# A change to a kernel

A Trainium2 kernel in raw Bass. Each change is traced through the code before it is run; then its result is given, and at the end why.

## The inputs

From the reference program:

~~~python
D_MODEL = 1024
BATCH = 1
SEQ = 2048
DEPTH = 1
N_MIXERS = 3
NORM_EPS = 1e-6
RW_HEAD = 64
RW_HEADS = D_MODEL // RW_HEAD
RW_WIDTH = RW_HEADS * RW_HEAD
RW_DECAY_RANK = 64
RW_AAA_RANK = 64
RW_VRES_RANK = 32
RW_GN_EPS = 64e-5
SSD_EXPAND = 2
SSD_WIDTH = SSD_EXPAND * D_MODEL
SSD_HEAD = 64
SSD_HEADS = SSD_WIDTH // SSD_HEAD
SSD_GROUPS = 8
SSD_STATE = 128
SSD_CONV = 4
SSD_CHUNK = 128
SSD_CONV_DIM = SSD_WIDTH + 2 * SSD_GROUPS * SSD_STATE
SB_HEAD = 64
SB_HEADS = D_MODEL // SB_HEAD
SB_WIDTH = SB_HEADS * SB_HEAD
SB_BLOCK = 128
SB_SCALE = 1.0 / math.sqrt(SB_HEAD)
MIX_WIDTH = D_MODEL
CONV_WIDTH = MIX_WIDTH // 2
ATTN_HEADS = 8
HEAD_DIM = (MIX_WIDTH - CONV_WIDTH) // ATTN_HEADS
ATTN_WIDTH = ATTN_HEADS * HEAD_DIM
CONV_K = 3
DILATED_CONFIGS = ((128, 1), (512, 4), (2048, 16))
Q_BLOCK = 128
NUM_BUCKETS = 32
MAX_DISTANCE = 1024
EPS = 1e-6
NEG = -1e30
_drawn_inputs = setup_inputs
def setup_inputs(seed=0):
    out = dict(first_inputs(seed))
    for name, value in second_inputs(seed + 1).items():
        if name != "x":
            out[name + "_2"] = value
    return out
def setup_inputs(seed=0):
    import zlib
    import numpy as np
    out = dict(_drawn_inputs(seed))
    spreads = {}
    factors = {'l0_w_up': 4.522,
     'l0_gn_b': 8.0,
     'conv_b_2': 8.0,
     'q_norm_w_2': 8.0,
     'k_norm_w_2': 8.0,
     'rel_bias_2': 3.568}
    for name, (base, spread) in spreads.items():
        noise = np.random.default_rng([zlib.crc32(name.encode()), seed]).standard_normal(out[name].shape)
        drawn = base * np.exp(spread * noise) if base else spread * noise
        out[name] = __import__('jax').numpy.asarray(drawn.astype(out[name].dtype))
    for name, factor in factors.items():
        out[name] = (out[name] * factor).astype(out[name].dtype)
    return out
~~~

## The kernel

This version passes the check below. Parts that the changes do not touch are left out, as marked.

~~~python
import math
from contextlib import ExitStack
import numpy as np
import concourse.bass as bass
from concourse import mybir
F32 = mybir.dt.float32
F16 = mybir.dt.float16
ALU = mybir.AluOpType
ACT = mybir.ActivationFunctionType
AX = mybir.AxisListType
ds = bass.ds
T = 2048
D = 1024
KT = D // 128
HALF = T // 2
HB = HALF // 512
RANK = 64
# ... lines 18 to 21 left out
NVEC = KT * len(VEC_NAMES)
DILATIONS = (1, 4, 16)
# ... lines 24 to 29 left out
HEADS = 8
DH = 64
OROW = HEADS * (DH + 2)
VROW = HEADS * (DH + 1)
class Semaphores:
    def __init__(self, nc, scope):
        self.nc, self.made = nc, []
        scope.callback(self.clear)
    def new(self, name):
        self.made.append(self.nc.alloc_semaphore(name))
# ... lines 40 to 74 left out
def product_parts(w_hi, w_lo, x_hi, x_lo):
    return ((w_hi, x_hi), (w_hi, x_lo), (w_lo, x_hi))
def projection_buffers(nc, c):
    QT = T // 4
    def sb(n, shape, dt=F32):
        return c.enter_context(nc.sbuf_tensor(f"pj_{n}", shape, dt))
# ... lines 81 to 86 left out
    w_lo = sb("w_lo", [128, KT, KT, 128], F32R)
    w_hi = sb("w_hi", [128, KT, KT, 128], F32R)
    out_sb = [sb(f"out{i}", [128, QT]) for i in range(2)]
    scaled = sb("scaled", [128, QT])
    sq = [scaled, out_sb[1]]
    ones, eps = sb("ones", [128, 128]), sb("eps", [128, 1])
    ps = [c.enter_context(nc.psum_tensor(f"pj_ps{i}", [128, QT], F32)) for i in range(2)]
    var = [c.enter_context(nc.psum_tensor(f"pj_var{i}", [128, QT], F32)) for i in range(4)]
    return x_lo, x_hi, x, w, w_lo, w_hi, out_sb, scaled, sq, ones, eps, ps, var
def projection_programs(sems, buffers, src, h, gain, vec, w_in, proj):
    QT = T // 4
    x_lo, x_hi, x, w, w_lo, w_hi, out_sb, scaled, sq, ones, eps, ps, var = buffers
# ... lines 99 to 104 left out
    s_diff, s_x, s_x_hi, s_x_lo, s_w_hi, s_w_lo = (sem(n) for n in ("diff", "x", "x_hi", "x_lo", "w_hi", "w_lo"))
    s_w = sem("w")
# ... lines 107 to 145 left out
    def gpsimd(pool):
        def difference(k, quarter, n):
            t0 = quarter * QT
# ... lines 149 to 184 left out
    def vector(dve, beside):
# ... lines 186 to 190 left out
        def blend(k, quarter, n, column):
            t0 = quarter * QT
# ... lines 193 to 200 left out
        def weights(q, j):
            dve.wait_ge(s_w_hi, q * KT + (j + 1))
            dve.tensor_tensor(w_lo[:, j], w[:], w_hi[:, j], ALU.subtract).then_inc(s_w_lo, 1)
# ... lines 204 to 218 left out
        def first(k):
# ... lines 220 to 236 left out
    def tensor(pe):
        def body(q, r, last):
# ... lines 239 to 244 left out
            for k in range(KT):
                if q == 0 and r == 0:
                    pe.wait_ge(s_x_lo, k + 3)
                parts = product_parts(w_hi[:, j, k, :], w_lo[:, j, k, :], x_hi[e][:, k, :], x_lo[e][:, k, :])
# ... lines 249 to 263 left out
    def scalar(act, beside):
# ... lines 265 to 267 left out
        def square(b, k):
# ... lines 269 to 281 left out
        def weights(q, j):
            act.wait_ge(s_w, q * (16 * KT) + (16 * j + 16))
            act.copy(w_hi[:, j], w[:]).then_inc(s_w_hi, 1)
        def body(q, r, last):
# ... lines 286 to 307 left out
            t0, j = r // KT * QT, r % KT
# ... lines 309 to 349 left out
def low_rank_buffers(nc, c):
    def sb(n, shape, dt=F32):
        return c.enter_context(nc.sbuf_tensor(f"lr_{n}", shape, dt))
    lo_w, here, back = (sb(n, [128, KT, 2 * RANK]) for n in ("lo_w", "here", "back"))
    w_hi, w_lo = ([sb(f"{n}{i}", [128, KT, 2 * RANK], F32R) for i in range(2)] for n in ("w_hi", "w_low"))
# ... lines 355 to 361 left out
    up_ps = [c.enter_context(nc.psum_tensor(f"lr_up{i}", [128, 2, 512], F32)) for i in range(3)]
    down_ps = [c.enter_context(nc.psum_tensor(f"lr_down{i}", [128, 512], F32)) for i in range(2)]
    return (lo_w, here, back, w_hi, w_lo, h_hi, h_lo, up, lo, out, rb, hot, flat, up_ps, down_ps)
def low_rank_programs(sems, buffers, projections, h, vec, w_in, w_up, a_up, proj, rel_bias, onehot, lines):
    NB = T // 512
    lo_w, here, back, w_hi, w_lo, h_hi, h_lo, up, lo, out, rb, hot, flat, up_ps, down_ps = buffers
# ... lines 368 to 374 left out
    s_w_hi, s_w_lo, s_h_hi, s_h_lo = (sem(n) for n in ("w_hi", "w_low", "h_hi", "h_low"))
# ... lines 376 to 442 left out
    def tensor(pe, between):
        def down(b):
            if b >= 2:
                pe.wait_ge(s_lo, 2 * (b - 1))
            for k in range(KT):
                pe.wait_ge(s_h_lo, KT * b + k + 1)
                for i in range(2):
                    parts = product_parts(w_hi[i][:, k, :], w_lo[i][:, k, :], h_hi[b % 2][:, k, i:i + 512],
# ... lines 451 to 480 left out
    def scalar(act, between):
        def low(b):
# ... lines 483 to 578 left out
def projections_to_dense(nc, low_rank, dense, proj, yT, vec, consts, gn_row, basic):
    with ExitStack() as c:
        sems = Semaphores(nc, c)
        space = ExitStack()
        def sb(n, shape, dt=F32):
            return space.enter_context(nc.sbuf_tensor(f"rw_{n}", shape, dt))
# ... lines 585 to 599 left out
        sq, am, bt, rk = (sb(n, tile) for n in ("sq", "am", "bt", "rk"))
# ... lines 601 to 614 left out
        PS = space.enter_context(nc.psum_tensor("rw_ps", [128, 8, 512], F32))
# ... lines 616 to 630 left out
        def bank(b, w):
# ... lines 632 to 647 left out
        TILES = T // 128
# ... lines 649 to 861 left out
        def _(dve):
            def recurrence(dve, beside):
# ... lines 864 to 895 left out
                def a_evict(n, i):
                    kind, jh = i // 2, i % 2
# ... lines 898 to 1019 left out
        def _(pe):
            def recurrence(pe):
# ... lines 1022 to 1182 left out
                def a_products(n, i):
                    src, jh = (bt, kt)[i // 2], i % 2
                    for jj in range(4):
                        for g, ci in ((0, 0), (1, 1), (0, 1), (1, 0)):
                            j = 4 * jh + jj
                            last = pe.matmul(bank(6 - 2 * jh + g, 128)[chunk(ci), jj, :], src[rows(g), j, chunk(ci)],
                                             ar[n.t % 2][rows(g), j, ci, :], start=True, stop=True, skip_group_check=True)
                    n.did(last, "a")
                def step(n, f, b):
# ... lines 1192 to 1219 left out
                    if b:
                        b.need("ysq")
                        b.need("y_sb")
                        b.did(sums_by_head(sq, 4), "var")
# ... lines 1224 to 1285 left out
            dense_tensor(pe, recurrence)
CW = D // 2
CB = CW // 128
def dense_buffers(nc, c, low):
# ... lines 1290 to 1295 stand in the diff
    with ExitStack() as first:
        y_hi, y_lo = (sb(first, n, [128, KT, 512], F32R) for n in ("y_hi", "y_lo"))
        res = [sb(first, f"res{i}", [128, 512]) for i in range(RING)]
        acc, ones = sb(first, "acc", [128, 512]), sb(first, "ones", [128, 128])
        sq = [sb(first, f"sq{i}", [128, 512]) for i in range(2)]
    with ExitStack() as second:
        gc, zu = sb(second, "gc", [128, T]), sb(second, "zu", [128, T + 2])
    with ExitStack() as third:
        first = sb(third, "first_table", [128, HEADS, 256]), sb(third, "first_qk", [128, 2, CB, 512])
    square, root = ([sb(c, f"{n}{i}", [128, HALF]) for i in range(2)] for n in ("square", "root"))
# ... lines 1306 to 1316 stand in the diff
    STEPS = NB * KT
    CONV, ATT = STEPS, STEPS + 4 * CB
# ... lines 1319 to 1325 stand in the diff
    START = {}
    def again(n):
        s, START[n] = spare.pop(0)
        return s
    s_y, s_out = ([again(n) for k in range(KT)] for n in ("y", "out"))
    s_w = [sem(f"w{i}") for i in range(2)]
    s_res = [sem(f"res{i}") for i in range(RING)]
    (s_w_hi, s_w_lo, s_y_hi, s_y_lo, s_y_free, s_mm, s_sum, s_square, s_acc, s_total, s_log, s_inv, s_scaled, s_high,
     s_low) = (sem(n) for n in ("w_hi", "w_lo", "y_hi", "y_lo", "y_free", "mm", "sum", "square", "acc", "total", "log",
                                "inv", "scaled", "high", "low"))
    s_vec, s_zero, s_cmm, s_gc, s_zu, s_tap, s_gb, s_sig, s_sil, s_yc, s_conv = (again(n) for n in (
        "vec", "zero", "cmm", "gc", "zu", "tap", "gb", "sig", "sil", "yc", "conv"))
    s_gain, s_one, s_amm, s_sq, s_raw, s_ms, s_var, s_root, s_back, s_norm, s_zsig, s_gate, s_ones = (again(n) for n in (
        "gain", "one", "amm", "sq", "raw", "ms", "var", "root", "back", "norm", "zsig", "gate", "ones"))
    s_store = [[again("store") for hv in range(2)] for i in range(2)]
    wo_cols, wi_cols = (a.rearrange("(k p) n -> p k n", p=128) for a in (w_out, w_in))
# ... lines 1342 to 1348 stand in the diff
        return slice(512 * b, 512 * b + 512)
    def half(hv, shift=0):
        return slice(HALF * hv + shift, HALF * hv + HALF + shift)
    def y_in(b, k):
# ... lines 1353 to 1357 left out
    def acc_bank(n):
        return PS[:, BANK_OF[n % BANKS], :]
    def var(b):
        return PS[:, 6 + b % 2, :]
    def half_bank(i):
        return PS[:, 2 * i:2 * i + 2, :].rearrange("p b t -> p (b t)")
    def flat(i, hv):
        return out[i][hv][:].rearrange("p a b e -> p (a b e)")[:, 0:HALF]
# ... lines 1366 to 1372 stand in the diff
        if N < ATT:
            g, m = divmod(N - CONV, 4)
            at = ORDER[m] * CW + 128 * g
        else:
            kind, i = divmod(N - ATT, CB)
            if N >= TILES - 2:
                i = CB - 1 - (N - (TILES - 2))
            at = SECTION[kind] * CW + 128 * i
        return wi_cols[:, :, at:at + 128]
# ... lines 1382 to 1385 left out
    def await_tile_read(eng, N):
        if N < CONV:
            eng.wait_ge(s_mm, N + 1)
        elif N < ATT:
            g, m = divmod(N - CONV, 4)
            eng.wait_ge(s_cmm, START["cmm"] + conv_mm(g, m, 1))
        else:
            t, i = divmod(N - ATT, 2)
            eng.wait_ge(s_amm, START["amm"] + att_mm(t, 1 if t >= 6 else i, 1))
    def await_evicted(eng, n):
        if n <= 16:
            eng.wait_ge(s_raw, START["raw"] + n)
        elif n <= 24:
            eng.wait_ge(s_gate, START["gate"] + n - 16)
        else:
            eng.wait_ge(s_raw, START["raw"] + n - 8)
    def last_in_slot(N):
        return max((M for M in range(N) if slot(M) == slot(N)), default=None)
    def sync(sp, before_sync):
        def load_w(N):
            if N >= TILES:
# ... lines 1407 to 1413 stand in the diff
            b, j = n // KT, n % KT
            sp.wait_ge(s_sum, n + 1)
            sp.dma_start(dst_v[:, j, cols(b)], x2(b, j)).then_inc(s_out[j], 16)
            if n + RING < STEPS:
                load_res(n + RING)
        def ahead():
            load_w(0)
# ... lines 1421 to 1424 left out
            load_w(1)
        before_sync(sp, ahead)
        load_w(2)
        for n in range(RING):
            load_res(n)
        y_stored(sp, T // 128)
        for n in range(STEPS):
            load_w(n + 3)
# ... lines 1433 to 1439 left out
        for N in range(CONV + 3, ATT + 3):
            load_w(N)
        for t in range(2 * CB):
            kind, c2 = divmod(t, 2)
            if t == 6:
# ... lines 1445 to 1450 stand in the diff
                skewed = skew[0:HEADS, QB - 1:QB - 1 + 128 * (SKEW - 1)].rearrange("n (p x) -> p n x", x=SKEW - 1)
                sp.dma_start(first[0][:], skewed[:, :, 0:256]).then_inc(s_first, 16)
# ... lines 1453 to 1459 stand in the diff
                        sp.wait_ge(s_norm, START["norm"] + n)
# ... lines 1461 to 1468 stand in the diff
        for k in range(KT):
            sp.wait_ge(s_out[k], START["out"] + 16 * NB)
        for i in range(2):
            for hv in range(2):
                sp.wait_ge(s_store[i][hv], START["store"] + 16 * 2 * CB)
    def gpsimd(pool, before_gpsimd):
        before_gpsimd(pool)
        pool.memset(ones[:], 1.0).then_inc(s_ones, 1)
        pool.memset(eps[:], EPS).then_inc(s_ones, 1)
        for b in range(NB):
            for j in range(1, KT):
# ... lines 1480 to 1483 left out
                pool.tensor_tensor(acc[:], acc[:], sq[n % 2][:], ALU.add).then_inc(s_acc, 1)
        pool.wait_ge(s_mm, STEPS)
        pool.memset(zu[:, 0:1], 0.0).then_inc(s_zero, 1)
        pool.memset(zu[:, T + 1:T + 2], 0.0).then_inc(s_zero, 1)
        for g in range(len(DILATIONS)):
            heads = slice(g * HEADS, (g + 1) * HEADS)
            pool.dma_start(skew[heads].rearrange("n (p x) -> n p x", x=SKEW),
                           lines[heads].unsqueeze(1).to_broadcast([HEADS, 128, SKEW])).then_inc(s_skew, 16)
        for i in range(2):
            for hv in range(2):
                pool.wait_ge(s_store[i][hv], START["store"] + 16 * 6)
                pool.memset(out[i][hv][:, :, :, DH:DH + 1], 1.0).then_inc(s_one, 1)
    def vector(dve, before_vector):
# ... lines 1497 to 1504 stand in the diff
        def add(n):
            b, j = n // KT, n % KT
            dve.wait_ge(s_mm, n + 1)
            dve.wait_ge(s_res[n % RING], 16 * (n // RING + 1))
            dve.tensor_tensor(x2(b, j), acc_bank(n), res[n % RING][:], ALU.add).then_inc(s_sum, 1)
# ... lines 1510 to 1514 left out
        def low(b, k):
            dve.wait_ge(s_high, KT * b + k + 1)
            dve.tensor_tensor(h2_lo[:, k, cols(b)], x2(b, k), h2_hi[:, k, cols(b)],
                              ALU.subtract).then_inc(s_low, 1)
# ... lines 1519 to 1527 left out
        for n in range(STEPS):
# ... lines 1529 to 1536 left out
            if b and 3 <= j < 7:
                low(b - 1, 2 * (j - 3))
                low(b - 1, 2 * (j - 3) + 1)
# ... lines 1540 to 1546 left out
        for k in range(KT):
            low(NB - 1, k)
# ... lines 1549 to 1551 left out
        dve.wait_ge(s_vec, START["vec"] + 16)
        for g in range(CB):
            N = CONV + 4 * g
            def tap(i):
                return vec[:, i, g:g + 1]
            weights(N + 2)
            for hv in range(2):
                dve.wait_ge(s_cmm, START["cmm"] + conv_mm(g, 1, hv))
                dve.wait_ge(s_gc, START["gc"] + 2 * g + hv + 1)
                dve.tensor_tensor(zu[:, half(hv, 1)], half_bank(2 + hv), gc[:, half(hv)],
# ... lines 1562 to 1564 left out
            dve.wait_ge(s_zu, START["zu"] + 2 * g + 2)
            if g:
                dve.wait_ge(s_conv, START["conv"] + 16 * g)
            dve.tensor_scalar(conv[:], zu[:, 0:T], tap(0), tap(3), ALU.mult, ALU.add).then_inc(s_tap, 1)
            for i in (1, 2):
                dve.wait_ge(s_tap, START["tap"] + 3 * g + i)
                dve.scalar_tensor_tensor(conv[:], zu[:, i:T + i], tap(i), conv[:],
                                         ALU.mult, ALU.add).then_inc(s_tap, 1)
            dve.wait_ge(s_tap, START["tap"] + 3 * g + 3)
            for hv in range(2):
                dve.wait_ge(s_cmm, START["cmm"] + conv_mm(g, 2, hv))
                dve.tensor_tensor(conv[:, half(hv)], half_bank(hv), conv[:, half(hv)], ALU.mult).then_inc(s_gb, 1)
# ... lines 1577 to 1579 left out
                dve.tensor_tensor(gc[:, half(hv)], half_bank(2 + hv), gc[:, half(hv)], ALU.mult).then_inc(s_sil, 1)
            dve.wait_ge(s_sil, START["sil"] + 2 * g + 2)
            dve.wait_ge(s_gb, START["gb"] + 2 * g + 2)
            dve.tensor_tensor(conv[:], conv[:], gc[:], ALU.mult).then_inc(s_yc, 1)
        dve.wait_ge(s_gain, START["gain"] + 16)
        dve.tensor_scalar(gain[:, 0:1], gain[:, 0:1], DH ** -0.5, None, ALU.mult).then_inc(s_gain, 1)
        dve.wait_ge(s_gain, START["gain"] + 17)
        for t in range(2 * CB):
# ... lines 1588 to 1597 stand in the diff
                            dve.wait_ge(s_norm, START["norm"] + n - 2)
                        dve.tensor_scalar(root[hv][:], half_bank(2 + hv), 1.0 / DH, EPS,
                                          ALU.mult, ALU.add).then_inc(s_var, 1)
                    if kind == 2:
                        dve.wait_ge(s_amm, START["amm"] + n)
                        dve.wait_ge(s_zsig, START["zsig"] + n - 16)
                        dve.wait_ge(s_store[i][hv], START["store"] + 16 * t)
                        dve.tensor_tensor(flat(i, hv), half_bank(hv), square[hv][:], ALU.mult).then_inc(s_gate, 1)
                if kind < 2:
                    for hv in range(2):
                        n = att_mm(t, i, hv)
                        d = flat(i, hv)
                        dve.wait_ge(s_root, START["root"] + n)
                        dve.reciprocal(root[hv][:], root[hv][:]).then_inc(s_back, 1)
                        dve.wait_ge(s_back, START["back"] + n)
# ... lines 1613 to 1620 stand in the diff
                pe.wait_ge(s_ones, START["ones"] + 2)
            pe.wait_ge(s_acc, (KT - 1) * (b + 1))
            if b >= 2:
                pe.wait_ge(s_scaled, KT * (b - 1))
            pe.matmul(var(b), ones[:], acc[:], start=True, stop=True).then_inc(s_total, 1)
        def channels(i, N, hv, between=None):
            for k in range(KT):
                parts = product_parts(w_hi[:, slot(N), k, :], w_lo[:, slot(N), k, :], h2_hi, h2_lo)
                for m, (wp, hp) in enumerate(parts):
                    for b in range(HB):
                        t0 = HALF * hv + 512 * b
                        last = pe.matmul(PS[:, 2 * i + b, :], wp, hp[:, k, t0:t0 + 512],
                                         start=k == 0 and m == 0, stop=k == KT - 1 and m == len(parts) - 1)
# ... lines 1634 to 1649 stand in the diff
            if n == 2:
                y_scaled(pe)
            pe.wait_ge(s_w_lo, n + 1)
            if n >= BANKS:
                pe.wait_ge(s_sum, n - BANKS + 1)
            for k in range(KT):
                if j == 0:
                    pe.wait_ge(s_y_lo, n + k + 1)
                parts = product_parts(w_hi[:, slot(n), k, :], w_lo[:, slot(n), k, :], y_hi[:, k, :], y_lo[:, k, :])
                for m, (wp, yp) in enumerate(parts):
                    last = pe.matmul(acc_bank(n), wp, yp, start=k == 0 and m == 0,
                                     stop=k == KT - 1 and m == len(parts) - 1)
# ... lines 1662 to 1666 left out
        for g in range(CB):
            for pair in range(2):
                for hv in range(2):
                    for m in (2 * pair, 2 * pair + 1):
                        N = CONV + 4 * g + m
                        if hv == 0:
                            pe.wait_ge(s_w_lo, N + 1)
# ... lines 1674 to 1678 left out
                        else:
                            pe.wait_ge(s_gc if m == 2 else s_zu, START["gc" if m == 2 else "zu"] + 2 * g + hv + 1)
                        between = (lambda: total(NB - 1)) if (g, m, hv) == (0, 0, 0) else None
                        channels(2 * (m % 2) + hv, N, hv, between).then_inc(s_cmm, 1)
        for t in range(2 * CB):
# ... lines 1684 to 1690 stand in the diff
                        pe.wait_ge(s_gb, START["gb"] + 2 * (CB - 1) + hv + 1)
# ... lines 1692 to 1698 stand in the diff
                if kind < 2:
                    for hv in range(2):
                        n = att_mm(t, i, hv)
                        pe.wait_ge(s_sq, START["sq"] + n)
# ... lines 1703 to 1706 left out
                        for b in range(HB):
                            last = pe.matmul(PS[:, 4 + 2 * hv + b, :], headsum, square[hv][:, cols(b)],
                                             start=True, stop=True)
                        last.then_inc(s_ms, 1)
    def scalar(act, before_scalar):
        def weights(N):
            if N >= TILES:
                return
# ... lines 1715 to 1722 stand in the diff
                    act.wait_ge(s_mm, KT * b)
                else:
                    act.wait_ge(s_y_free, (KT - 1) * (b - 1) + k + 1)
            act.wait_ge(s_y[k], START["y"] + 16 * (b + 1))
            act.copy(y_hi[:, k, :], y_in(b, k)).then_inc(s_y_hi, 1)
        def squared(n):
            b, j = n // KT, n % KT
            act.wait_ge(s_sum, n + 1)
            if j == 0:
                act.wait_ge(s_total, b)
                target = acc
            else:
                act.wait_ge(s_acc, (KT - 1) * b + max(j - 2, 0))
                target = sq[n % 2]
            act.activation(target[:], x2(b, j), ACT.Square).then_inc(s_square, 1)
        def inverse_root(b):
            if b == 0:
                act.wait_ge(s_ones, START["ones"] + 2)
            act.wait_ge(s_total, b + 1)
            act.activation(var(b), var(b), ACT.Ln, scale=1.0 / D, bias=eps[:]).then_inc(s_log, 1)
            act.wait_ge(s_log, b + 1)
            act.activation(var(b), var(b), ACT.Exp, scale=-0.5).then_inc(s_inv, 1)
        def high(b, k):
            act.wait_ge(s_scaled, KT * b + k + 1)
            act.copy(h2_hi[:, k, cols(b)], x2(b, k)).then_inc(s_high, 1)
# ... lines 1748 to 1756 left out
        act.dma_start(vec[:], cvec).then_inc(s_vec, 16)
        act.dma_start(gain[:], gains).then_inc(s_gain, 16)
# ... lines 1759 to 1777 left out
        for g in range(CB):
            N = CONV + 4 * g
            weights(N + 2)
            for hv in range(2):
# ... lines 1782 to 1784 left out
                act.copy(gc[:, half(hv)], half_bank(hv)).then_inc(s_gc, 1)
            weights(N + 3)
            weights(N + 4)
            for hv in range(2):
                act.wait_ge(s_zu, START["zu"] + 2 * g + 2)
                act.wait_ge(s_cmm, START["cmm"] + conv_mm(g, 3, hv))
                act.activation(gc[:, half(hv)], half_bank(2 + hv), ACT.Sigmoid).then_inc(s_sig, 1)
                if hv == 0:
                    weights(N + 5)
            act.wait_ge(s_yc, START["yc"] + g + 1)
            act.dma_start(y2[128 * g:128 * g + 128, :], conv[:]).then_inc(s_conv, 16)
        for t in range(2 * CB):
# ... lines 1797 to 1807 stand in the diff
                        if n > 2:
                            act.wait_ge(s_ms, START["ms"] + n - 2)
                        act.activation(square[hv][:], half_bank(hv), ACT.Square).then_inc(s_sq, 1)
                    if kind != 2 and t:
                        act.wait_ge(s_store[i][hv], START["store"] + 16 * t)
                    if kind < 2:
                        act.copy(flat(i, hv), half_bank(hv)).then_inc(s_raw, 1)
                    elif kind == 3:
                        act.wait_ge(s_one, START["one"] + 2 * i + hv + 1)
                        act.copy(out[i][hv][:, :, :, 0:DH],
                                 half_bank(hv).rearrange("p (a b d) -> p a b d", a=4, d=DH)).then_inc(s_raw, 1)
                    else:
                        await_evicted(act, n - 2)
                        act.wait_ge(s_ms, START["ms"] + 16)
                        act.activation(square[hv][:], half_bank(hv), ACT.Sigmoid).then_inc(s_zsig, 1)
                if kind < 2:
# ... lines 1824 to 1831 stand in the diff
    half_b = BUCKETS // 2
    exact = half_b // 2
    out = np.zeros((BUCKETS + 1, len(DILATIONS), SKEW), np.float32)
    for g, dil in enumerate(DILATIONS):
# ... lines 1836 to 1845 left out
def window_steps():
    steps, tiles = [], []
    def residue(g, first, length, part):
# ... lines 1849 to 1851 left out
        if blocks == 1:
            tiles.append((first, dil, QB))
            steps.append((g, 128, 64, first, first, [(0, 128, base)]))
            return
        start, stop = (part * blocks // 2, (part + 1) * blocks // 2) if part is not None else (0, blocks)
        for n in range(start, stop + 1):
            lo, hi = max(0, QB * n - WINDOW_HALF), min(length, QB * (n + 1) - WINDOW_HALF)
            tiles.append((first + dil * lo, dil, hi - lo))
        for n in range(start, stop):
            lo, at = max(0, QB * n - WINDOW_HALF), base + n - start
            sizes = [tiles[at][2], tiles[at + 1][2]]
            parts = [(0, sizes[0], at), (sizes[0], sizes[1], at + 1)]
            steps.append((g, sum(sizes), 64 if n == 0 else 0, first + dil * QB * n, first + dil * lo, parts))
    residue(0, 0, T, 0)
    for g, dil in enumerate(DILATIONS):
# ... lines 1867 to 1871 left out
def window_buffers(nc, c):
    def sb(n, shape, dt=F32):
        return c.enter_context(nc.sbuf_tensor(f"wa_{n}", shape, dt))
# ... lines 1875 to 1880 left out
    ob = [sb(f"ob{i}", [128, HEADS, DH + 2]) for i in range(NO)]
# ... lines 1882 to 1890 left out
def window_programs(sems, buffers, first, qk_dram, v_rows, skew, s_skew, s_first, ident, partial):
    NG = len(DILATIONS)
    STEPS, TILES = window_steps()
    NS = len(STEPS)
    NV, NO = 8, 6
    EARLY = len([t for t, step in enumerate(STEPS[0:8]) if step[4] + step[1] <= 512])
    table, qk, vt, sc, p, pt, ob, qs, ks, S_PS, P_PS, O_PS = buffers
# ... lines 1898 to 1906 left out
    STAGED = [t for t, step in enumerate(STEPS) if step[0] > 0]
    LAST_USE = [max(t for t, step in enumerate(STEPS) if any(n == i for _, _, n in step[5]))
                for i in range(len(TILES))]
    def columns(b):
        return slice(512 * b, 512 * b + 512)
    def quarter_of(t):
        g, w, col, q0, k0, parts = STEPS[t]
        return 3 if g else max(q0 + QB - 1, k0 + w - 1) // 512
    def store(sp, t):
        g, w, col, q0, k0, parts = STEPS[t]
# ... lines 1917 to 1930 left out
        last = max(STAGED)
        eng.wait_ge(s_reduced, 4 * last + 4)
        eng.wait_ge(s_scores, 4 * last + 4)
    def sync(sp, beside):
        def load_qk(b):
            for i in range(2):
                sp.dma_start(qk[i][:, :, columns(b)],
                             qk_dram[i].rearrange("(j p) t -> p j t", p=128)[:, :, columns(b)]).then_inc(s_qk[b], 16)
        for b in range(2):
            for i in (2 * b, 2 * b + 1):
                first, dil, rows = TILES[i]
                sp.dma_start(vt[i][0:rows, :], v_rows[first:first + rows, :]).then_inc(s_vt[i], 16)
            load_qk(b)
        loaded = 4
        for t in range(NS):
            if t in (2, 4):
                load_qk(1 + t // 2)
            while loaded < len(TILES) and loaded <= max(n for _, _, n in STEPS[min(t + 3, NS - 1)][5]):
                first, dil, rows = TILES[loaded]
# ... lines 1950 to 1958 left out
    def gpsimd(pool):
# ... lines 1960 to 1967 left out
        for n, t in enumerate(STAGED):
            g, w, col, q0, k0, parts = STEPS[t]
# ... lines 1970 to 1978 left out
    def vector(dve, beside):
        def reduce(t, n):
            g, w, col, q0, k0, parts = STEPS[t]
# ... lines 1982 to 1999 left out
        def weights(t, n):
            g, w, col, q0, k0, parts = STEPS[t]
            pair = 4 * t + n
            dve.wait_ge(s_turned, pair + 1)
            if pair >= 2:
                dve.wait_ge(s_values, pair - 1)
            if all(rows == 128 for _, rows, _ in parts):
                last = dve.tensor_copy(pt[pair % 2][:, :, 0:len(parts), :], P_PS[pair % 2][:, :, 0:len(parts), :])
            else:
                for k, (_, rows, _) in enumerate(parts):
                    last = dve.tensor_copy(pt[pair % 2][0:rows, :, k, :], P_PS[pair % 2][0:rows, :, k, :])
            last.then_inc(s_weights, 1)
# ... lines 2012 to 2025 left out
    def tensor(pe):
        def scores(t, hf):
            g, w, col, q0, k0, parts = STEPS[t]
# ... lines 2029 to 2049 left out
        def turn(t, n):
            g, w, col, q0, k0, parts = STEPS[t]
# ... lines 2052 to 2060 left out
        def values(t, n):
            g, w, col, q0, k0, parts = STEPS[t]
# ... lines 2063 to 2094 left out
    def scalar(act, beside):
        def exps(t, n):
            g, w, col, q0, k0, parts = STEPS[t]
# ... lines 2098 to 2107 left out
        def copy(t, hf):
            act.wait_ge(s_values, 4 * t + 2 * hf + 2)
            act.copy(ob[t % NO][:, 4 * hf:4 * hf + 4, 0:DH + 1],
                     O_PS[hf][:, 0:4 * (DH + 1)].rearrange("p (h e) -> p h e", e=DH + 1)).then_inc(s_copied, 1)
# ... lines 2112 to 2122 left out
def attention_and_output(nc, window, buffers, partial, z_gate, y_conv, w_out, residual, dst, ident):
    NG, NB, BANKS, RING = len(DILATIONS), T // 512, 6, 3
    with ExitStack() as c:
# ... lines 2126 to 2128 left out
        def sb(n, shape, dt=F32):
            return c.enter_context(nc.sbuf_tensor(f"mo_{n}", shape, dt))
        def sem(n):
            return sems.new(f"mo_{n}")
        later = [[sb(f"{n}{j}", [128, KT, 128], F32R) for j in range(1, KT)] for n in ("w_hi", "w_lo")]
        y1 = [sb(f"{n}1", [128, KT, 512], F32R) for n in ("y_hi", "y_lo")]
# ... lines 2135 to 2137 left out
        res, out = ([sb(f"{n}{i}", [128, 512]) for i in range(RING)] for n in ("res", "out"))
        part = [sb(f"part{i}", [128, 2, NG, HEADS, DH + 2]) for i in range(2)]
        w_hi, w_lo = ([sb(f"{n}0", [128, KT, 128], F32R)] + rest for n, rest in zip(("w_hi", "w_lo"), later))
        y_hi, y_lo = ([sb(f"{n}0", [128, KT, 512], F32R), rest] for n, rest in zip(("y_hi", "y_lo"), y1))
        conv = sb("conv", [128, CB, 512])
# ... lines 2143 to 2146 left out
        ps = [c.enter_context(nc.psum_tensor(f"mo_ps{i}", [128, 512], F32)) for i in range(BANKS)]
        turned = [c.enter_context(nc.psum_tensor(f"mo_turned{i}", [128, CB, 128], F32)) for i in range(2)]
        s_w, s_res, s_out = ([sem(f"{n}{i}") for i in range(k)] for n, k in (("w", 2), ("res", RING), ("out", RING)))
# ... lines 2150 to 2164 left out
        def _(sp):
            def load_w(j):
                if j >= 2:
                    sp.wait_ge(s_w_lo, j - 1)
                sp.dma_start(w[j % 2][:], w_cols[:, :, quarter(j)]).then_inc(s_w[j % 2], 16)
            def load_conv(b):
                if b:
                    sp.wait_ge(s_conv_lo, CB * b)
                sp.dma_start(conv[:], conv_v[:, :, cols(b)]).then_inc(s_conv, 16)
# ... lines 2174 to 2183 left out
            def load_res(n):
                if n < NB * KT:
                    sp.dma_start(res[n % RING][:], res_v[:, n % KT, cols(n // KT)]).then_inc(s_res[n % RING], 16)
# ... lines 2187 to 2210 left out
            for b in range(NB):
                for j in range(KT):
# ... lines 2213 to 2216 left out
                    sp.dma_start(dst_v[:, j, cols(b)], out[n % RING][:]).then_inc(s_out[n % RING], 16)
# ... lines 2218 to 2240 left out
        def _(dve):
            def weights(j):
                dve.wait_ge(s_w_hi, j + 1)
                dve.tensor_tensor(w_lo[j][:], w[j % 2][:], w_hi[j][:], ALU.subtract).then_inc(s_w_lo, 1)
# ... lines 2245 to 2292 left out
            def low(b, i):
# ... lines 2294 to 2373 left out
        def _(pe):
            def products(b, j, ks):
                n = b * KT + j
                for k in ks:
                    parts = product_parts(w_hi[j][:, k, :], w_lo[j][:, k, :], y_hi[b % 2][:, k, :], y_lo[b % 2][:, k, :])
# ... lines 2379 to 2427 left out
            def weights(j):
                act.wait_ge(s_w[j % 2], 16 * (j // 2 + 1))
                act.copy(w_hi[j][:], w[j % 2][:]).then_inc(s_w_hi, 1)
# ... lines 2431 to 2470 left out
def build(nc, xT, vecs, gn_row, consts, w_in, w_up, a_up, w_out, w_in2, cvec, gains, rel_bias, onehot, w_out2, outT,
          dbg=None):
    NG = len(DILATIONS)
# ... lines 2474 to 2476 left out
        return nc.dram_tensor(n, shape, F32, kind="Internal").ap()
    proj, yT, x2T = dram("proj", (7, D, T)), dram("yT", (D, T)), dram("x2T", (D, T))
    y_conv, z_gate = dram("y_conv", (CW, T)), dram("z_gate", (CW, T))
    qk_dram, v_rows = dram("qk_dram", (2, CW, T)), dram("v_rows", (T, VROW))
    lines = dram("lines", (NG * HEADS, SKEW))
    skew, partial = dram("skew", (NG * HEADS, 128 * SKEW)), dram("partial", (NG, T, OROW))
    with ExitStack() as c:
        sems = Semaphores(nc, c)
        vec = c.enter_context(nc.sbuf_tensor("vec", [128, NVEC], F32))
# ... lines 2486 to 2504 left out
        def dense(stage_sems, recurrence, spare):
            with ExitStack() as c4:
                with nc.sbuf_tensor("early_hi", [128, KT, T], F32) as early_hi:
                    with nc.sbuf_tensor("early_lo", [128, KT, T], F32) as early_lo:
                        pass
                h2_hi, h2_lo = (c4.enter_context(nc.sbuf_tensor(n, [128, KT, T], F32R)) for n in ("h2_hi", "h2_lo"))
                buffers = dense_buffers(nc, c4, 1110)
# ... lines 2512 to 2522 left out
def kernel(**inputs):
# ... lines 2524 to 2528 left out
    conv = np.concatenate([a["conv_w_2"], a["conv_b_2"][None]])
# ... lines 2530 to 2545 left out
~~~

## The check

Each version is built for the chip and then run in the instruction-level simulator with its race detector on. The run must end, and the outputs must be finite and agree with the reference within bounds. A version can fail by a data race, a semaphore race, a deadlock, NaN or inf, wrong values, a read of memory that it has not written, or a refusal by the build. The simulator fills memory that was never written with NaN and refuses most reads of bytes that still belong to an earlier tile.

## Change 1, to the kernel above

~~~diff
--- before.py
+++ after.py
@@ -1290,6 +1290,8 @@
     def sb(scope, n, shape, dt=F32):
         return scope.enter_context(nc.sbuf_tensor(f"dm_{n}", shape, dt))
     RING = 3
+    with ExitStack() as four:
+        v_lo = sb(four, "v_lo", [128, RING + 1, KT, 128], F32R)
     w_lo = sb(c, "w_lo", [128, RING, KT, 128], F32R)
     w1 = sb(c, "w1", [128, KT, 128])
     vec, gain, eps = sb(c, "vec", [128, 4, CB]), sb(c, "gain", [128, 2]), sb(c, "eps", [128, 1])
@@ -1306,11 +1308,15 @@
     sb(c, "edge", [128, 8])
     conv = sb(c, "conv", [128, T])
     out = [[sb(c, f"out{i}{hv}", [128, 4, 4, DH + 1]) for hv in range(2)] for i in range(2)]
+    with ExitStack() as raw:
+        w2 = sb(raw, "w2", [128, KT, 128])
     sb(c, "space", [128, low])
+    with ExitStack() as four:
+        v_hi = sb(four, "v_hi", [128, RING + 1, KT, 128], F32R)
     w_hi = sb(c, "w_hi", [128, RING, KT, 128], F32R)
-    w = [sb(c, "w0", [128, KT, 128]), w1]
+    w = [sb(c, "w0", [128, KT, 128]), w1, w2, root[0]]
     PS = c.enter_context(nc.psum_tensor("dm_ps", [128, 8, 512], F32))
-    return w, w_hi, w_lo, vec, gain, eps, y_hi, y_lo, res, acc, ones, sq, gc, zu, square, root, conv, out, PS, first
+    return v_hi, v_lo, w, w_hi, w_lo, vec, gain, eps, y_hi, y_lo, res, acc, ones, sq, gc, zu, square, root, conv, out, PS, first
 def dense_programs(sems, buffers, recurrence, spare, src, w_out, residual, dst, gain2, h2, early, w_in, cvec, y2, qk,
                    v_rows, gains, headsum, z_gate, lines, skew, s_skew, s_first):
     NB, BANKS, RING = T // 512, 6, 3
@@ -1319,7 +1325,7 @@
     TILES = ATT + 4 * CB
     h2_hi, h2_lo = h2
     early_hi, early_lo = early
-    w, w_hi, w_lo, vec, gain, eps, y_hi, y_lo, res, acc, ones, sq, gc, zu, square, root, conv, out, PS, first = buffers
+    v_hi, v_lo, w, w_hi, w_lo, vec, gain, eps, y_hi, y_lo, res, acc, ones, sq, gc, zu, square, root, conv, out, PS, first = buffers
     y_made, y_scaled, y_stored, solved = recurrence
     def sem(n):
         return sems.new(f"dm_{n}")
@@ -1342,7 +1348,7 @@
     src_v, res_v, dst_v = (a.rearrange("(j p) t -> p j t", p=128) for a in (src, residual, dst))
     rows = {n: qk[n].rearrange("(j p) t -> j p t", p=128) for n in range(2)}
     rows[2] = z_gate.rearrange("(j p) t -> j p t", p=128)
-    v_tiles = v_rows.rearrange("(b q p) e -> b p q e", q=4, p=128)
+    v_tiles = v_rows.rearrange("(b q p) e -> b p q e", q=2, p=128)
     ORDER, SECTION = (2, 0, 1, 3), (4, 5, 7, 6)
     BANK_OF = (2, 3, 4, 5, 0, 1)
     def cols(b):
@@ -1366,7 +1372,15 @@
     def slot(N):
         if N < TILES - 2:
             return N % RING
-        return 2 if N == TILES - 2 else 1
+        return RING if N == TILES - 2 else 2
+    def raw(N):
+        if N == TILES - 1:
+            return w[3][:].rearrange("p (k c) -> p k c", c=128)
+        return w[2 if N == TILES - 2 else N % 2][:]
+    def high_of(N):
+        return v_hi[:, RING] if N == TILES - 2 else w_hi[:, slot(N)]
+    def low_of(N):
+        return v_lo[:, RING] if N == TILES - 2 else w_lo[:, slot(N)]
     def weight_cols(N):
         if N < CONV:
             return wo_cols[:, :, 128 * (N % KT):128 * (N % KT) + 128]
@@ -1407,7 +1421,9 @@
                 return
             if N >= 2:
                 sp.wait_ge(s_w_lo, N - 1)
-            sp.dma_start(w[N % 2][:], weight_cols(N)).then_inc(s_w[N % 2], 16)
+            if N == TILES - 1:
+                sp.wait_ge(s_norm, START["norm"] + 16)
+            sp.dma_start(raw(N), weight_cols(N)).then_inc(s_w[N % 2], 16)
         def load_res(n):
             sp.dma_start(res[n % RING][:], res_v[:, n % KT, cols(n // KT)]).then_inc(s_res[n % RING], 16)
         def store(n):
@@ -1445,6 +1461,7 @@
                 sp.wait_ge(s_gate, START["gate"] + 8)
                 sp.wait_ge(s_conv, START["conv"] + 16 * CB)
                 sp.wait_ge(s_skew, 16 * len(DILATIONS))
+                sp.wait_ge(s_w_lo, TILES)
                 for i in range(2):
                     for hv in range(2):
                         sp.wait_ge(s_store[i][hv], START["store"] + 16 * 4)
@@ -1453,7 +1470,11 @@
                 for i in range(2):
                     sp.dma_start(first[1][:, i], qk[i].rearrange("(j p) t -> p j t", p=128)[:, :, 0:512]).then_inc(s_first, 16)
             for i in range(2):
-                load_w(ATT + 2 * t + i + 3)
+                N = ATT + 2 * t + i
+                if N + 3 < TILES - 1:
+                    load_w(N + 3)
+                if N + 3 == TILES - 2:
+                    load_w(TILES - 1)
                 for hv in range(2):
                     n = 4 * t + 2 * i + hv + 1
                     if kind < 2:
@@ -1461,8 +1482,8 @@
                     else:
                         await_evicted(sp, n)
                     if kind == 3:
-                        target = v_tiles[2 * i + hv, :, :, 4 * (DH + 1) * c2:4 * (DH + 1) * (c2 + 1)]
-                        made = out[i][hv][:].rearrange("p a b e -> p a (b e)")
+                        target = v_tiles[4 * c2 + 2 * i + hv]
+                        made = out[i][hv][:].rearrange("p (q a) b e -> p q (a b e)", q=2)
                     else:
                         target, made = rows[kind][2 * c2 + i, :, half(hv)], flat(i, hv)
                     sp.dma_start(target, made).then_inc(s_store[i][hv], 16)
@@ -1497,8 +1518,10 @@
         def weights(N):
             if N >= TILES:
                 return
+            if N == TILES - 2:
+                dve.wait_ge(s_w_lo, N)
             dve.wait_ge(s_w_hi, N + 1)
-            dve.tensor_tensor(w_lo[:, slot(N)], w[N % 2][:], w_hi[:, slot(N)], ALU.subtract).then_inc(s_w_lo, 1)
+            dve.tensor_tensor(low_of(N), raw(N), high_of(N), ALU.subtract).then_inc(s_w_lo, 1)
         def y_low(b, k):
             dve.wait_ge(s_y_hi, KT * b + k + 1)
             dve.tensor_tensor(y_lo[:, k, :], y_in(b, k), y_hi[:, k, :], ALU.subtract).then_inc(s_y_lo, 1)
@@ -1588,10 +1611,14 @@
             kind, c2 = divmod(t, 2)
             for i in range(2):
                 N = ATT + 2 * t + i
-                if N < TILES - 3:
+                if N + 2 < TILES - 2:
                     weights(N + 2)
+                if N == TILES - 5:
+                    weights(TILES - 2)
                 for hv in range(2):
                     n = att_mm(t, i, hv)
+                    if N == TILES - 5 and hv == 1:
+                        weights(TILES - 1)
                     if kind < 2:
                         dve.wait_ge(s_ms, START["ms"] + n)
                         if n > 2:
@@ -1613,8 +1640,6 @@
                         dve.wait_ge(s_raw, START["raw"] + n)
                         dve.scalar_tensor_tensor(d, d, gain[:, kind:kind + 1], root[hv][:],
                                                  ALU.mult, ALU.mult).then_inc(s_norm, 1)
-                if N == TILES - 3:
-                    weights(TILES - 1)
     def tensor(pe, before_tensor):
         def total(b):
             if b == 0:
@@ -1634,16 +1659,22 @@
                 if between and k == 2:
                     between()
             return last
-        def token_rows(N, hv, t0):
-            both = slice(slot(N), slot(N) + 2) if slot(N) < slot(N + 1) else slice(slot(N + 1), slot(N) + 1)
-            for q in range(4):
-                for k in range(KT):
-                    parts = product_parts(w_hi[:, both, k, :], w_lo[:, both, k, :], h2_hi, h2_lo)
-                    for m, (wp, hp) in enumerate(parts):
-                        last = pe.matmul(half_bank(hv)[:, 256 * q:256 * q + 256],
-                                         hp[:, k, t0 + 128 * q:t0 + 128 * q + 128], wp,
-                                         start=k == 0 and m == 0, stop=k == KT - 1 and m == len(parts) - 1)
+        def token_rows(bank, t0, columns):
+            for k in range(KT):
+                parts = product_parts(v_hi[:, columns, k, :], v_lo[:, columns, k, :], h2_hi, h2_lo)
+                for m, (wp, hp) in enumerate(parts):
+                    last = pe.matmul(PS[:, bank, 128 * columns.start:128 * columns.stop], hp[:, k, t0:t0 + 128], wp,
+                                     start=k == 0 and m == 0, stop=k == KT - 1 and m == len(parts) - 1)
             return last
+        def value_rows(hv, t0):
+            if t0 == 0:
+                pe.wait_ge(s_w_lo, TILES - 2)
+                token_rows(0, 0, slice(0, 2))
+                pe.wait_ge(s_w_lo, TILES)
+                token_rows(0, 0, slice(2, 4))
+            else:
+                token_rows(2 * hv, t0, slice(0, 4))
+            return token_rows(2 * hv + 1, t0 + 128, slice(0, 4))
         before_tensor(pe)
         for n in range(STEPS):
             b, j = n // KT, n % KT
@@ -1684,7 +1715,8 @@
             kind, c2 = divmod(t, 2)
             for i in range(2):
                 N = ATT + 2 * t + i
-                pe.wait_ge(s_w_lo, N + 2 if kind == 3 and i == 0 else N + 1)
+                if kind < 3:
+                    pe.wait_ge(s_w_lo, N + 1)
                 for hv in range(2):
                     n = att_mm(t, i, hv)
                     if n <= 2:
@@ -1692,7 +1724,7 @@
                     else:
                         await_evicted(pe, n - 2)
                     if kind == 3:
-                        last = token_rows(N - i, hv, 512 * (2 * i + hv))
+                        last = value_rows(hv, 256 * (4 * c2 + 2 * i + hv))
                     else:
                         last = channels(hv, N, hv)
                     last.then_inc(s_amm, 1)
@@ -1715,8 +1747,10 @@
             M = last_in_slot(N)
             if M is not None:
                 await_tile_read(act, M)
+            if N == TILES - 2:
+                act.wait_ge(s_w_lo, N - 1)
             act.wait_ge(s_w[N % 2], 16 * (N // 2 + 1))
-            act.copy(w_hi[:, slot(N)], w[N % 2][:]).then_inc(s_w_hi, 1)
+            act.copy(high_of(N), raw(N)).then_inc(s_w_hi, 1)
         def y_high(b, k):
             if b:
                 if k == KT - 1:
@@ -1797,11 +1831,15 @@
             kind, c2 = divmod(t, 2)
             for i in range(2):
                 N = ATT + 2 * t + i
-                if N < TILES - 3:
+                if N + 2 < TILES - 2:
                     weights(N + 2)
+                if N == TILES - 5:
+                    weights(TILES - 2)
                 for hv in range(2):
                     n = att_mm(t, i, hv)
                     act.wait_ge(s_amm, START["amm"] + n)
+                    if N == TILES - 5 and hv == 1:
+                        weights(TILES - 1)
                     if kind < 2:
                         if n == 1:
                             act.wait_ge(s_yc, START["yc"] + CB)
@@ -1824,8 +1862,6 @@
                     for hv in range(2):
                         act.wait_ge(s_var, START["var"] + att_mm(t, i, hv))
                         act.activation(root[hv][:], root[hv][:], ACT.Sqrt).then_inc(s_root, 1)
-                if N == TILES - 3:
-                    weights(TILES - 1)
         act.wait_ge(s_conv, START["conv"] + 16 * CB)
     return sync, gpsimd, vector, tensor, scalar
 def bucket_constants():
~~~

### Trace

1. Hunks in order.
- `dense_buffers`: `v_lo` and `v_hi` (4 slots of 4096 B per partition) are opened and closed in a scope before `w_lo` and `w_hi` (3 slots); `w2` likewise before `space`; `w` gains `w2` and `root[0]`; the return and the unpacking grow.
- `v_tiles`: `q=2`, shape [8, 128, 2, 520].
- `slot`, `raw`, `high_of`, `low_of`: tile TILES-2 goes to slot 3 of `v_hi`/`v_lo` through `w2`; tile TILES-1 goes to slot 2 through `root[0]`.
- `load_w`: destination `raw(N)`, new wait `s_norm >= 16`.
- Sync at t == 6: new wait `s_w_lo >= TILES`; the load schedule moves; the V store takes new patterns.
- DVE and ACT `weights`: new operands, new `s_w_lo` waits, tiles TILES-2 and TILES-1 moved earlier.
- PE: `token_rows`/`value_rows` read `v_hi`/`v_lo`, banks 0 to 3; the `s_w_lo` wait leaves kind 3.

2. Numbers. NB = 4, STEPS = CONV = 32, CB = 4, ATT = 48, TILES = 64. Attention step t, i has N = 48 + 2t + i. V tiles are 60 to 63. New slots: 60→0, 61→1, 62→3, 63→2. TILES-5 = 59 is t = 5, i = 1. `att_mm` is left out; the sync line `n = 4 * t + 2 * i + hv + 1` gives its form. START offsets are omitted below.

3. Column order. `weight_cols` has `i = CB - 1 - (N - (TILES - 2))`: tile 62 carries column block 3, tile 63 block 2. With 62 in slot 3 and 63 in slot 2, slots 0 to 3 hold blocks 0 to 3 in order. Consistent.

4. Sync loads. `range(CONV + 3, ATT + 3)` ends at 50. In the t loop `N + 3 < 63` loads 51 to 62; at N = 59 both 62 and 63 are loaded. `s_w[0]` targets 16·32 for tile 62 and `s_w[1]` 16·32 for 63. Load 62 waits `s_w_lo >= 61`, so tile 60's DMA on the same semaphore was already consumed; load 63 waits `s_w_lo >= 62`, covering tile 61. One DMA in flight per semaphore.

5. Can the moved order deadlock? ACT: weights(60) at N = 58, weights(61) and weights(62) at N = 59, weights(63) at hv = 1 after `s_amm >= 24`. DVE runs the same order, so increments of `s_w_lo` stay in tile order. Load 62 needs DVE weights(60), done at N = 58. Load 63 needs DVE weights(61), which needs ACT weights(61): slot 1, M = 58, `s_amm >= 22`, and the load of 61 issued at N = 58. ACT weights(63): `last_in_slot(63)` = 59, `s_amm >= 24`. PE at n = 24 needs `await_evicted(22)`, `s_gate >= 6`, whose `s_store` waits concern stores of t = 4, which sync issued before N = 59. DVE gate 23 waits `s_store[1][0] >= 80`, also t = 4. ACT sigmoid 23 precedes weights(63) and needs gate 21. At t = 6 sync waits `s_w_lo >= 64`, which depends on nothing sync issues later. No cycle.

6. `root[0]` as raw buffer: [128, 1024] fp32, viewed [128, 8, 128], legal for DMA, ACT and DVE. Its last earlier reader is the normalising `scalar_tensor_tensor` with n ≤ 16; `sp.wait_ge(s_norm, START["norm"] + 16)` orders the DMA behind it. Kinds 2 and 3 do not touch `root`.

7. Where do the extra slots lie? `v_lo` starts where `w_lo` then starts, as the passing overlays (`first`, `second`, `third`) show for released scopes. Slot 3 of `v_lo` is bytes 12288 to 16384, the place of `w1`. Slot 3 of `v_hi` is the place of `w0`. `w2` lies on `space` and probably the start of `w_hi`... `space` is 1110·4 = 4440 B and `w2` is 4096 B, so `w2` fits inside `space`; the guess about `w_hi` is wrong. No growth of the total: each overlay is covered by live tensors allocated after it.

8. Is the overlay ordered in time? ACT writes `v_hi[:, 3]` over `w0`, last read by DVE for tile 60; `act.wait_ge(s_w_lo, N - 1)` = 61 covers it. DVE writes `v_lo[:, 3]` over `w1`, last read by DVE for tile 61; `dve.wait_ge(s_w_lo, N)` = 62 covers it. Neither `w0` nor `w1` is loaded again. Whether an earlier stage still uses the bytes under `space` is decided in left-out lines; load 62 comes late, after `s_w_lo >= 61`.

9. PE waits and PSUM. n = 25 (t0 = 0): `s_w_lo >= 62` for slots 0, 1, then `>= 64` for slots 2, 3. Bank 0 gets two groups in sequence, columns 0:256 then 256:512. The Trainium skill's page PSUM — Partial Sum Buffer states that a first matmul clears the written bits over the bank but not the data; the first group is finished and is not accumulated onto again, so its values stay. Each later matmul writes 512 fp32 columns, one bank. t0 = 256·(4c2 + 2i + hv) runs 0 to 1792, plus 128: all 2048 tokens. `await_evicted(pe, n - 2)` frees banks 2hv, 2hv+1.

10. Eviction and store. `half_bank(hv)` as a=4, b=4, d=64: a = 0, 1 are token tile 0 (heads 0-3, 4-7), a = 2, 3 tile 1. `made` regroups to [128, 2, 520], matching `v_tiles[4 * c2 + 2 * i + hv]`, indices 0 to 7. Values would be right.

11. Who writes the bytes the matmuls read, and under which name? `token_rows` reads `v_hi[:, columns, k, :]` and `v_lo[:, columns, k, :]`. At n = 25 the first call has `columns = slice(0, 2)`: slots 0 and 1. `high_of(N)` returns `v_hi[:, RING] if N == TILES - 2 else w_hi[:, slot(N)]`, so tiles 60, 61 and 63 are written as `w_hi[:, 0]`, `w_hi[:, 1]`, `w_hi[:, 2]`, and `low_of` does the same with `w_lo`. Only slot 3 is ever written under `v_hi`/`v_lo`. Slots 0 to 2 of these names have no writer in the printed code; their bytes were last written through the tensors `dm_w_hi` and `dm_w_lo`. The passing overlays shown write before reading under each name (`gc` by copy, `zu` by memset and `tensor_tensor`, `first` by DMA). The check states that most reads of bytes still belonging to another tile are refused. The first matmul of `token_rows(0, 0, slice(0, 2))` is such a read, on every schedule.

12. Remaining: is the new wait `s_w_lo >= TILES` needed before `first` loads? It orders those DMAs after the last reads of the raw buffers and causes no harm. The removed `N == TILES - 3` blocks carried only weights(63), now issued earlier. The moving operand [128, 4, 128] of F32R gives 512 output columns, within the limit.

13. Weighing. Order, counts, PSUM use and layout close. The fault left is step 11: PE reads `v_hi` slots 0 and 1, owned by `w_hi`, at the first V matmul, certain on every schedule and met before any output is affected. The forecast is a refused read of another tile's bytes; a pass would need the simulator to accept the alias by address.

Verdict before the run: it reads memory that it has not written, or goes out of bounds (chance of passing: 22 in 100).

### Result

The version read memory that it had not written, or went out of bounds.

~~~text
RuntimeError: Attempt to read data for sbuf tensor dm_v_hi (id: 133) accessed memory that's potentially conflicting with
  - dm_w_hi (line 1291, 
~~~

## Trying a fix

Step 11 found it: `token_rows` reads slots through `dm_v_hi` (id 133) whose bytes `dm_w_hi` wrote, the name the cut message lists at line 1291. `dm_v_lo` has the same slip with `dm_w_lo`. Every tile must be written and read under the four-slot names.

~~~diff
--- before.py
+++ after.py
@@ -1317,5 +1317,5 @@
     w = [sb(c, "w0", [128, KT, 128]), w1, w2, root[0]]
     PS = c.enter_context(nc.psum_tensor("dm_ps", [128, 8, 512], F32))
-    return v_hi, v_lo, w, w_hi, w_lo, vec, gain, eps, y_hi, y_lo, res, acc, ones, sq, gc, zu, square, root, conv, out, PS, first
+    return v_hi, v_lo, w, v_hi, v_lo, vec, gain, eps, y_hi, y_lo, res, acc, ones, sq, gc, zu, square, root, conv, out, PS, first
 def dense_programs(sems, buffers, recurrence, spare, src, w_out, residual, dst, gain2, h2, early, w_in, cvec, y2, qk,
                    v_rows, gains, headsum, z_gate, lines, skew, s_skew, s_first):
~~~

`w_hi` and `w_lo` in the programs now name the four-slot tensors, so all writers and readers of slots 0 to 3 agree; the three-slot tensors only hold the space. Addresses, counts and waits stay. `w0` and `w1` still share bytes with slot 3, which is written only after their last reads and read afterwards. The risk is ownership tracked more coarsely than by byte, or a hidden conflict of `w2` with an earlier stage under `space`. A pass is the likelier end. Chance of passing: 77 in 100.

The patched version passed the check.

The run confirms that one set of names removes the refusal; the patched version was not run on a chip. Addresses, instructions and waits stay, so the program does the same as before and only the check is quieted. No overlap is given up, but the tensors `dm_w_hi` and `dm_w_lo` now only reserve space. "Every tile must be written and read under the four-slot names" is too wide: only tiles 60 to 63 are read by `token_rows`.

## Why change 1 failed

The rule comes from the check's statement: most reads of bytes last written through another tensor name are refused. Before the change `token_rows` read `w_hi[:, both, k, :]` and `w_lo[:, both, k, :]`, the names that wrote the bytes.

By the code, only the checker objects here: the aliased bytes hold the intended weights, and `pe.wait_ge(s_w_lo, TILES - 2)` and `pe.wait_ge(s_w_lo, TILES)` order the reads behind the writes (not run on a chip).

The trace in hindsight. The forecast was right, by the real cause. Step 11 decided it. Step 7 corrected its own guess that `w2` reaches `w_hi` (4096 B inside 4440 B); it inferred the overlay from the allocation order, and the message bears that out for `v_hi` and `w_hi`. Steps 2 and 5 rested on the left-out `att_mm`, step 8 on left-out earlier users of `space`; the pass of the patched version shows no second fault there. The result settles step 13's doubt: the simulator does not accept the alias by address.

To carry over. When a change overlays a new SBUF tensor on a live one and reads through the new name, list the writer of every slot read and check that it writes under that same name, since the simulator refuses most such reads even when the bytes are right.
